# A change to a kernel

A Trainium2 kernel in raw Bass. Each change is traced through the code before it is run; then its result is given, and at the end why.

## The inputs

From the reference program:

~~~python
D_MODEL = 1024
BATCH = 1
SEQ = 512
DEPTH = 1
ATTN_HEADS = 8
HEAD_DIM = 64
ATTN_WIDTH = ATTN_HEADS * HEAD_DIM
CONV_GROUPS = 8
CONV_CH = D_MODEL - ATTN_WIDTH
MIX_WIDTH = ATTN_WIDTH + CONV_CH
IN_COLS = 3 * ATTN_WIDTH + 2 * CONV_CH
CONV_KERNEL = 31
MOBA_BLOCK = 256
MOBA_TOPK = 3
Q_CHUNK = 128
NUM_BUCKETS = 32
MAX_DISTANCE = 128
D_FF = -(-8 * D_MODEL // (3 * 256)) * 256
RMS_EPS = 1e-6
LN_EPS = 1e-5
NEG_INF = -1e30
ATTN_SCALE = HEAD_DIM ** -0.5
DEPTH_2 = 2
ROT_DIM = HEAD_DIM // 4
ROPE_THETA = 500000.0
Q_BLOCK = 128
EPS = 1e-6
FOX_HEADS = D_MODEL // (2 * HEAD_DIM)
FOX_WIDTH = FOX_HEADS * HEAD_DIM
FOX_FGATE_BIAS = 3.0
DIFF_V_DIM = 2 * HEAD_DIM
DIFF_HEADS = D_MODEL // (2 * DIFF_V_DIM)
DIFF_WIDTH = DIFF_HEADS * DIFF_V_DIM
DSA_HEADS = D_MODEL // (2 * HEAD_DIM)
DSA_NOPE = HEAD_DIM - ROT_DIM
DSA_WIDTH = DSA_HEADS * HEAD_DIM
DSA_KV_RANK = 128
IDX_HEADS = 4
IDX_DIM = 64
IDX_TOPK_MAX = 256
SB_HEADS = D_MODEL // (2 * HEAD_DIM)
D_FF_2 = 2816
def setup_inputs(seed=0):
    out = dict(first_inputs(seed))
    for name, value in second_inputs(seed + 1).items():
        if name != "x":
            out[name + "_2"] = value
    return out
def setup_inputs(seed=0):
    import zlib
    import numpy as np
    out = dict(_drawn_inputs(seed))
    spreads = {}
    factors = {'mix_norm_g': 3.44,
     'conv_ln_g': 2.782,
     'ffn_norm_g': 3.068,
     'ffn_norm_2': 2.965,
     'final_norm_2': 8.077,
     'ev_fgate_b_2': 26.624,
     'ev_subln_2': 4.281,
     'od_kv_norm_2': 8.0,
     'ffn_conv_b_2': 2.908}
    for name, (base, spread) in spreads.items():
        noise = np.random.default_rng([zlib.crc32(name.encode()), seed]).standard_normal(out[name].shape)
        drawn = base * np.exp(spread * noise) if base else spread * noise
        out[name] = __import__('jax').numpy.asarray(drawn.astype(out[name].dtype))
    for name, factor in factors.items():
        out[name] = (out[name] * factor).astype(out[name].dtype)
    return out
~~~

## The kernel

This version passes the check below. Parts that the changes do not touch are left out, as marked.

~~~python
from contextlib import ExitStack
import math
import numpy as np
import concourse.bass as bass
from concourse import mybir
F32 = mybir.dt.float32
F32R = mybir.dt.float32r
BF16 = mybir.dt.bfloat16
I32 = mybir.dt.int32
ALU = mybir.AluOpType
ACT = mybir.ActivationFunctionType
AX = mybir.AxisListType
P = 128
S = 512
D = 1024
DC = D // P
HD = 64
HEADS = 8
# ... lines 19 to 26 left out
DIFFH = 4
SCALE = HD ** -0.5
# ... lines 29 to 57 left out
FILL, LOWS = {}, {}
_f = _l = 0
for _name, _h, _k in FILLS:
    FILL[_name], LOWS[_name] = _f, _l
# ... lines 62 to 87 left out
def plan_units():
    units, n, m, k = {1: [], 2: [], 3: []}, 0, 0, 0
    for group, (t, kind, p) in enumerate((t, kind, p) for t, kind in KINDS for p in range(4)):
        m = 0 if p == 0 else m
        for qt in range(QT):
            u = Unit()
            u.t, u.kind, u.p, u.qt, u.w = t, kind, p, qt, P * (qt + 1)
            u.n, u.m, u.group, u.first, u.last = n, m, group, qt == 0, qt == QT - 1
            n, m, k = n + 1, m + 1, k + (kind != "sb")
# ... lines 97 to 103 stand in the diff
    return [UNITS[t][i:i + 16] for i in range(0, len(UNITS[t]), 16)]
SEMS = (
    "consts", "x_in", "x_in2", "pos_in", "bias_in", "rows_out", "bias_out", "fg_out", "nc_in",
    "whi", "wlo", "slab",
    "sq", "sums", "root", "rstd", "u",
    "ahi", "alo", "x",
# ... lines 110 to 117 left out
    "sc", "taken", "ex", "rc", "pr", "tr", "pt", "pv", "sb_act", "sb_dve",
    "df_e2", "df_sq", "df_sum", "df_ln", "df_root", "oev",
)
def build(nc, weights, vectors, x_in, positions, bias_rows, buckets, uk, uv,
          squares, ramp, out):
    ctx = ExitStack()
    decay_dram = nc.dram_tensor("decay_rows_scratch", (HEADS, S), F32, kind="Internal").ap()
    rows_dram = nc.dram_tensor("bias_rows_scratch", (HEADS, 640), F32, kind="Internal").ap()
    with ctx:
        def sb(name, shape, dt=F32):
            return ctx.enter_context(nc.sbuf_tensor(name, shape, dt))
        sb("to_kilobyte", [P, 224])
        xT = sb("xT", [P, DC, S])
        a_hi = sb("a_hi", [P, DC, S], F32R)
# ... lines 132 to 135 left out
        tmp = sb("tmp", [P, 6, S])
        cosT = sb("cosT", [P, S])
        sinT = sb("sinT", [P, S])
        vec = sb("vec", [P, NCOL])
        sq_f = sb("sq_f", [P, 3, P])
        causal = sb("causal", [P, 520], BF16)
        ident_b = sb("ident_b", [P, P], BF16)
        small = sb("small", [P, 16])
        stat = sb("stat", [P, 8, 4])
        sb("to_kilobyte2", [P, 208])
        ones, ident, rotm = sq_f[:, 0, :], sq_f[:, 1, :], sq_f[:, 2, :]
        tri_b = causal[:, 384:512]
        def col(name, i=0):
            return vec[:, COL[name] + i:COL[name] + i + 1]
# ... lines 150 to 154 left out
        ring1, pT1, qk1, v1, bias_t, cu, cacc, brow, bb, oh = area(
            *[(n + "1", s, d) for n, s, d in common],
            ("qk1", [P, 8, S], F32), ("v1", [P, QT, 512], F32), ("bias_t", [P, HEADS, S], F32),
            ("cu", [P, 4, PADL + S], F32), ("cacc", [P, 4, S], F32), ("brow", [HEADS, 640], F32),
            ("bb", [33, HEADS], F32), ("oh", [33, 640], F32))
        ring2, pT2, qk2, v2, ncb, cq_t = area(
            *[(n + "2", s, d) for n, s, d in common],
            ("qk2", [P, 16, S], F32), ("v2", [P, QT, 1024], F32), ("ncb", [P, HEADS, S], F32),
            ("cq_t", [P, QT, HEADS], F32))
        ring3, pT3, qk3, v3, ckv, v4, wuk, wuv, iwq, score, selm, max8 = area(
            *[(n + "3", s, d) for n, s, d in common],
            ("qk3", [P, 16, S], F32), ("v3", [P, QT, 512], F32), ("ckv", [P, S], F32),
            ("v4", [P, QT, 512], F32), ("wuk", [RANK, 4, P], F32), ("wuv", [P, 512], F32), ("iwq", [P, QT, IDXH], F32),
            ("score", [P, 3, S], F32), ("selm", [P, 4, S], BF16), ("max8", [P, 3, 8], F32))
        fg = ring2[0:HEADS, 4:7, :]
        RING = {1: ring1, 2: ring2, 3: ring3}
        PT = {1: pT1, 2: pT2, 3: pT3}
        QK = {1: qk1, 2: qk2, 3: qk3}
        V = {1: v1, 2: v2, 3: v3}
        ps = ctx.enter_context(nc.psum_tensor("ps", [P, 8, 512], F32))
        BX, BT, BO = 3, 4, 6
        KEYS = (1, 2, 3, 0)
# ... lines 177 to 182 left out
        def lanes_of(u):
            return (0,) if u.kind == "diff" else (0, 1)
        sem = {name: ctx.enter_context(nc.semaphore("s_" + name)) for name in SEMS}
# ... lines 186 to 207 left out
        def _(pool):
            def wait(name, value):
                pool.wait_ge(sem[name], value)
# ... lines 211 to 218 left out
            for h in range(HEADS):
# ... lines 220 to 238 left out
            pool.dma_start(decay_dram, fg[:, 2, :]).then_inc(sem["fg_out"], 16)
            wait("fg_out", 16)
            for h in range(HEADS):
                row = bass.AP(tensor=decay_dram.tensor, offset=h * S, ap=[[0, P], [1, S]])
# ... lines 243 to 252 stand in the diff
                                            cq_t[:, u.qt, h:h + 1], None, ALU.add).then_inc(sem["age"], 1)
                wait("age", 2 * u.m + 2)
                own = tmp[:, a:a + 2, u.w - P:u.w]
                nc.gpsimd.tensor_tensor(own, own, tri_b.unsqueeze(1).to_broadcast([P, 2, P]), ALU.add
# ... lines 257 to 264 left out
        def _(pe):
            def wait(name, value):
                pe.wait_ge(sem[name], value)
# ... lines 268 to 271 left out
            def feature_major(slot, bank, hi, lo, k0, nk, start, stop, fill=None, halves=(0, 1), at=0):
                for k in range(nk):
                    if fill is not None:
                        fill(k0 + k)
                    for half in halves:
# ... lines 277 to 281 left out
                        last = pe.matmul(dst, wl, hi[:, k0 + k, :], start=False,
                                         stop=stop and k == nk - 1)
                return last
            def token_major(slot, bank):
                for t in range(QT):
                    dst = ps[:, bank + t // 2, (t % 2) * 256:(t % 2) * 256 + 256]
                    for k in range(DC):
# ... lines 289 to 292 left out
                        last = pe.matmul(dst, al, w_hi[:, slot, c:c + 256], start=False, stop=k == DC - 1)
                return last
            def in_fill(name):
                return lambda k: wait("alo", LOWS[name] + k + 1)
            def project(name, j, fill=None, halves=(0, 1), tokens=False):
# ... lines 298 to 300 left out
                if tokens:
                    last = token_major(n % 2, bank)
                else:
                    last = feature_major(n % 2, bank, a_hi, a_lo, 0, DC, True, True, fill, halves)
                last.then_inc(sem["slab"], 1)
            def late_sum(k):
                wait("acc", 7 * LATE[k] + 7)
                pe.matmul(ps[:, BT, :], ones, tmp[:, 3, :], start=True, stop=True).then_inc(sem["sums"], 1)
            def last_out(name):
                n, o = BASE[name] + 3, PAIR[name] + 3
                slab_waits(n, o)
                for k in range(DC):
                    last = feature_major(n % 2, 2 * (o % 2), a_hi, a_lo, k, 1, k == 0, k == DC - 1, at=k)
                    last.then_inc(sem["afree" if k < DC - 1 else "slab"], 1)
# ... lines 315 to 318 left out
            def out_half(name, j, k0, fill=lambda k: None):
# ... lines 320 to 322 left out
                for k in range(k0, k0 + 4):
                    fill(k)
                    for half in range(2):
# ... lines 326 to 330 left out
                        last = pe.matmul(dst, wl, a_hi[:, k, :], start=False, stop=k == DC - 1)
                if k0:
                    last.then_inc(sem["slab"], 1)
            def out_proj(name, fill):
                wait("oev", UNITS[int(fill[-1])][-1].group + 1)
                wait("alo", LOWS[fill] + (4 if fill != "att3" else 0))
# ... lines 337 to 375 left out
            def rotate(t, r, chunk):
                if r >= 2:
                    wait("rope_t", r - 1)
                pe.matmul(ps[:, BT + r % 2, :], rotm, QK[t][:, chunk, :], start=True,
                          stop=True).then_inc(sem["rot"], 1)
            def scores(u):
# ... lines 382 to 384 left out
                for lane in range(2):
                    f = lane_rows(lane)
                    if u.kind == "dsa":
                        qq, kk = qk3[f, 4 + u.p, q], qk3[f, KEYS[u.p], 0:u.w]
                    else:
                        c = 8 if u.kind in ("diff", "sb") else 0
                        qq, kk = QK[u.t][f, c + u.p, q], QK[u.t][f, c + 4 + u.p, 0:u.w]
                    m = pe.matmul(lane_scores(u, lane), qq, kk, start=True, stop=u.kind != "sb")
                    if u.kind != "sb":
                        m.then_inc(sem["sc"], 1)
                if u.kind == "sb":
# ... lines 396 to 398 left out
            def turn(u):
                for lane in lanes_of(u):
                    diff = u.kind == "diff"
                    wait("pr", 2 * u.n + (2 if diff else lane + 1))
                    if u.n >= 1:
                        wait("pt", 2 * (u.n - 1) + (2 if diff else lane + 1))
                    e = lane_ring(u, lane)
                    for b in range(u.qt + 1):
                        m = pe.transpose(ps[:, BT + lane, b * P:(b + 1) * P], e[:, b * P:(b + 1) * P], ident)
                    m.then_inc(sem["tr"], 2 if diff else 1)
            def values(u):
                wait("pt", 2 * u.n + 2)
                if u.first and u.group >= 2:
                    wait("oev", u.group - 1)
                q = slice(u.qt * P, (u.qt + 1) * P)
                for b in range(u.qt + 1):
                    for lane in lanes_of(u):
                        h = 2 * u.p + lane
                        p = PT[u.t][:, (2 * u.n + lane) % 4, b * P:(b + 1) * P]
                        if u.kind == "diff":
                            vv, dst = v2[:, b, 512 + u.p * P:512 + (u.p + 1) * P], ps[:, BO + u.group % 2, q]
                        else:
                            vv = (v4 if u.kind == "dsa" else V[u.t])[:, b, h * HD:(h + 1) * HD]
                            dst = ps[lane_rows(lane), BO + u.group % 2, q]
                        m = pe.matmul(dst, vv, p, start=b == 0, stop=b == u.qt)
                m.then_inc(sem["pv"], 1)
# ... lines 425 to 440 left out
            def attend(run):
                n, kind = len(run), run[0].kind
                for i in range(-AHEAD, n + 4):
                    if i + AHEAD < n:
                        scores(run[i + AHEAD])
                    if 0 <= i < n:
# ... lines 447 to 453 stand in the diff
                            wait("df_ln", h)
                        pe.matmul(ps[:, BT + 1, :], ones, tmp[:, 0, :], start=True, stop=True
                                  ).then_inc(sem["df_sum"], 1)
            pe.wait_ge(sem["consts"], 32)
            for c in range(DC):
                norm_sum(0, c)
            for j in range(10):
                project("in1", j, in_fill("norm0") if j == 0 else None, tokens=j >= 8)
                if j == 0:
                    pe.wait_ge(sem["bias_in"], 32)
                    pe.matmul(ps[0:HEADS, 6, :], bb[:, :], oh[:, 0:512], start=True, stop=True)
                    pe.matmul(ps[0:HEADS, 7, 0:P], bb[:, :], oh[:, 512:640], start=True,
                              stop=True).then_inc(sem["brow_mm"], 1)
            wait("qkv", 6)
            attend(runs_of(1)[0])
            wait("taps", 4 * TAPS)
            for c in range(4):
                pe.matmul(ps[:, BT, :], ones, cacc[:, c, :], start=c == 0, stop=c == 3
                          ).then_inc(sem["ln_sum"], 1)
            wait("oev", UNITS[1][-1].group + 1)
            out_half("out1", 0, 0)
            for c in range(4):
                wait("ln_act", c + 1)
                pe.matmul(ps[:, BT + 1, :], ones, tmp[:, c, :], start=c == 0, stop=c == 3
                          ).then_inc(sem["ln_sum"], 1)
            out_half("out1", 1, 0)
            for j in range(2):
                out_half("out1", j, 4, lambda k: wait("alo", LOWS["att1"] + k - 3))
# ... lines 482 to 486 left out
            pe.matmul(ps[:, 6, 0:2], sq_f[0:HD, 0, :], small[0:HD, 0:2], start=True,
# ... lines 488 to 493 left out
            for bank, tiles in ((BT, (3, 0, 1)), (BT + 1, (5, 2, 4))):
# ... lines 495 to 503 left out
            for t in range(QT):
                m = pe.transpose(ps[:, 7, t * 8:t * 8 + 8], fg[:, 1, t * P:(t + 1) * P],
                                 sq_f[0:HEADS, 1, 0:HEADS])
# ... lines 507 to 510 left out
                    wait("qkv", QKV["in2"] + j)
                    rotate(2, r, 8 + r)
            for j in range(10, 13):
                project("in2", j, tokens=True)
# ... lines 515 to 522 stand in the diff
            def latent():
                wait("kv_sq", 1)
                wait("rtok", 2)
                pe.matmul(ps[:, 6, :], ones, tmp[:, 2, :], start=True, stop=True).then_inc(sem["kv_sum"], 1)
# ... lines 527 to 586 left out
        def _(act):
            A = nc.scalar
            def wait(name, value):
                act.wait_ge(sem[name], value)
            def split(n):
# ... lines 592 to 596 left out
                A.copy(w_hi[:, n % 2, :], raw[:, n % 2, :]).then_inc(sem["whi"], 1)
            def squares_of(k, c):
# ... lines 599 to 606 left out
                A.activation(tmp[:, c % 2, :], xT[:, c, :], ACT.Square).then_inc(sem["sq"], 1)
            def root(k):
# ... lines 609 to 612 left out
                A.activation(tmp[:, 5, :], tmp[:, 4, :], ACT.Exp, scale=-0.5).then_inc(sem["rstd"], 1)
            def parts(name, a):
                for c in range(DC):
                    wait("u", DC * a + c + 1)
                    A.copy(a_hi[:, c, :], tmp[:, 2 + c % 2, :]).then_inc(sem["ahi"], 1)
# ... lines 618 to 626 left out
            def high(name, k, c):
# ... lines 628 to 632 left out
                A.activation(a_hi[:, c, :], xT[:, c, :], ACT.Copy, scale=col("gain", DC * (3 if k == 2 else k) + c)
                             ).then_inc(sem["ahi"], 1)
# ... lines 635 to 649 left out
            def squares_twice(c):
# ... lines 651 to 653 left out
                A.activation(tmp[:, c % 2, :], xT[:, c, :], ACT.Square).then_inc(sem["sq"], 1)
                A.activation(tmp[:, 2 + 2 * (c % 2), :], xT[:, c, :], ACT.Square, scale=col("gain", DC * 2 + c)
                             ).then_inc(sem["sq3"], 1)
            def roots_twice():
# ... lines 658 to 661 left out
                A.activation(tmp[:, 0, :], tmp[:, 4, :], ACT.Exp, scale=-0.5).then_inc(sem["r23_act"], 1)
                A.activation(tmp[:, 1, :], tmp[:, 4, :], ACT.Exp, scale=-1.0).then_inc(sem["r23_act"], 1)
# ... lines 664 to 667 left out
                A.activation(tmp[:, 1, :], tmp[:, 4, :], ACT.Exp, scale=-0.5).then_inc(sem["r23_act"], 1)
# ... lines 669 to 680 left out
            def ffn_first():
                with act.Fori(0, FC // 2) as i:
                    act.preload_act_table_set("silu_and_others")
                    for j in range(2):
# ... lines 685 to 687 left out
                        A.copy(w_hi[:, n % 2, :], raw[:, n % 2, :]).then_inc(sem["whi"], 1)
# ... lines 689 to 691 left out
                        A.copy(h_hi[:, i * 2 + j, :], tmp[:, 3 + j, :]).then_inc(sem["hhi"], 1)
            def ffn_conv(name, f):
                cols = COL["ffn2" if f == 1 else "ffn3"]
                with act.Fori(0, FC // 2) as i:
                    act.preload_act_table_set("silu_and_others")
                    for j in range(2):
# ... lines 698 to 700 left out
                        A.copy(w_hi[:, n % 2, :], raw[:, n % 2, :]).then_inc(sem["whi"], 1)
                        for g in (1, 0):
# ... lines 703 to 710 left out
                            A.activation(tmp[:, 3 + j if g else 2, :], tmp[:, g, :], ACT.Identity,
                                         bias=b, scale=w).then_inc(sem["lin"], 1)
# ... lines 713 to 715 left out
                        A.copy(h_hi[:, i * 2 + j, :], tmp[:, 3 + j, :]).then_inc(sem["hhi"], 1)
            def exps(u):
                for lane in range(2):
# ... lines 719 to 721 left out
                    A.activation(e, e, ACT.Exp, bias=stat[:, slot, 0:1], scale=-1.0,
                                 accum_out=stat[:, slot, 1:2]).then_inc(sem["ex"], 1)
            def sticks(u):
                for lane in range(2):
# ... lines 726 to 728 left out
                    A.activation(tmp[:, (2 * u.m + lane) % 6, 0:u.w], lane_scores(u, lane), ACT.Sigmoid, scale=-1.0
# ... lines 730 to 734 left out
            def move(u):
                if u.n >= 2:
                    wait("pv", u.n - 1)
                for lane in lanes_of(u):
                    diff = u.kind == "diff"
                    wait("tr", 2 * u.n + (2 if diff else lane + 1))
                    A.copy(PT[u.t][:, (2 * u.n + lane) % 4, 0:u.w], ps[:, BT + lane, 0:u.w]
                           ).then_inc(sem["pt"], 2 if diff else 1)
            def out_chunk(u):
                return (4 if u.kind in ("diff", "sb") else 0) + u.p
            def attend(run):
                n, kind = len(run), run[0].kind
                ends = {i: u for i, u in enumerate(run) if u.last}
# ... lines 748 to 785 stand in the diff
            act.wait_ge(sem["consts"], 32)
            wait("rope_dve", 1)
            root(0)
# ... lines 789 to 795 left out
            A.activation(cosT[:, :], tmp[:, 1, :], ACT.Sin, bias=col("half_pi"), scale=-1.0
                         ).then_inc(sem["rope_act"], 1)
            for j in range(10):
# ... lines 799 to 807 left out
                if j >= 4:
                    wait("slab", n + 1)
                    bank = ps[:, 2 * (o % 2):2 * (o % 2) + 2, :]
                    if j < 8:
                        A.activation(qk1[:, 2 * (j - 4):2 * (j - 4) + 2, :], bank, ACT.Copy,
                                     scale=SCALE if j < 6 else 1.0).then_inc(sem["qkv"], 1)
# ... lines 814 to 817 left out
            attend(runs_of(1)[0])
            for c in range(4):
                wait("ln_dve", c + 1)
                A.activation(tmp[:, c, :], cacc[:, c, :], ACT.Square).then_inc(sem["ln_act"], 1)
            wait("ln_sum", 8)
            A.activation(tmp[:, 4, :], ps[:, BT + 1, :], ACT.Ln, bias=col("ln_eps"), scale=1.0 / 512
                         ).then_inc(sem["ln_act"], 1)
            wait("ln_act", 5)
            A.activation(tmp[:, 5, :], tmp[:, 4, :], ACT.Exp, scale=-0.5).then_inc(sem["ln_act"], 1)
            for c in range(4):
                wait("ln_dve", 5 + c)
                A.activation(tmp[:, c, :], cacc[:, c, :], ACT.Silu, bias=col("ln_b", c),
                             scale=col("ln_g", c)).then_inc(sem["ln_act"], 1)
                wait("ln_act", 7 + c)
                A.copy(a_hi[:, 4 + c, :], tmp[:, c, :]).then_inc(sem["ahi"], 1)
# ... lines 833 to 837 left out
            A.activation(small[:, 2:4], ps[:, 6, 0:2], ACT.Exp).then_inc(sem["lam_act"], 1)
            for j in range(13):
                split(BASE["in2"] + j + 2)
                if j == 0:
                    wait("fg_dve", 1)
                    A.activation(fg[:, 1, :], fg[:, 0, :], ACT.Abs).then_inc(sem["fg_act"], 1)
                    wait("fg_act", 1)
                    A.activation(fg[:, 1, :], fg[:, 1, :], ACT.Exp, scale=-1.0).then_inc(sem["fg_act"], 1)
# ... lines 846 to 853 stand in the diff
            root(5)
            for j in range(11):
                split(BASE["in3"] + j + 2)
                if j == 2:
                    wait("qkv", QKV["in3"] + 3)
                    A.activation(tmp[:, 2, :], ckv[:, :], ACT.Square).then_inc(sem["kv_sq"], 1)
                if j == 3:
                    wait("kv_sum", 1)
                    A.activation(tmp[:, 4, :], ps[:, 6, :], ACT.Ln, bias=col("eps"), scale=1.0 / RANK
                                 ).then_inc(sem["kv_root"], 1)
                    wait("kv_root", 1)
                    A.activation(tmp[:, 3, :], tmp[:, 4, :], ACT.Exp, scale=-0.5).then_inc(sem["kv_root"], 1)
# ... lines 866 to 872 left out
                if j in (5, 6):
                    for t in (2 * j - 10, 2 * j - 9):
                        wait("v_mm", t + 1)
                        A.copy(v4[:, t, :], ps[:, 6 + t % 2, :]).then_inc(sem["v_ev"], 1)
            attend(runs_of(3)[0])
            act.preload_act_table_set("natural_log_exp_and_others")
            attend(runs_of(3)[1])
# ... lines 880 to 884 left out
        def _(dve):
            Vv = nc.vector
            def wait(name, value):
                dve.wait_ge(sem[name], value)
# ... lines 889 to 894 left out
            def low(c, src, n):
                wait("ahi", n)
                Vv.tensor_tensor(a_lo[:, c, :], src, a_hi[:, c, :].bitcast(F32), ALU.subtract
                                 ).then_inc(sem["alo"], 1)
            def normed(k, name, a):
                wait("rstd", ROOT[k])
                for c in range(DC + 1):
                    if c < DC:
                        if c >= 2:
                            wait("alo", LOWS[name] + c - 1)
                        Vv.scalar_tensor_tensor(out=tmp[:, 2 + c % 2, :], in0=xT[:, c, :],
                                                scalar=col("gain", DC * k + c), in1=tmp[:, 5, :],
                                                op0=ALU.mult, op1=ALU.mult).then_inc(sem["u"], 1)
                    if c:
                        low(c - 1, tmp[:, 2 + (c - 1) % 2, :], FILL[name] + c)
            def normed_residual(k):
                wait("rstd", ROOT[k])
                for c in range(DC):
                    Vv.scalar_tensor_tensor(out=xT[:, c, :], in0=xT[:, c, :],
                                            scalar=col("gain", DC * k + c), in1=tmp[:, 5, :],
                                            op0=ALU.mult, op1=ALU.mult).then_inc(sem["x"], 1)
# ... lines 916 to 928 left out
            def low_x(name, k, c):
                wait("ahi", FILL[name] + c + 1)
                Vv.scalar_tensor_tensor(out=a_lo[:, c, :], in0=xT[:, c, :],
                                        scalar=col("gain", DC * (3 if k == 2 else k) + c),
                                        in1=a_hi[:, c, :].bitcast(F32), op0=ALU.mult, op1=ALU.subtract
                                        ).then_inc(sem["alo"], 1)
# ... lines 935 to 1031 left out
            def taps(count):
                for _ in range(count):
# ... lines 1034 to 1038 left out
                    if j == 0:
                        wait("glu", c + 1)
                        Vv.tensor_scalar(cacc[:, c, :], src, col("conv_w", c * TAPS), col("conv_b", c),
                                         ALU.mult, ALU.add).then_inc(sem["taps"], 1)
# ... lines 1043 to 1049 left out
            def move_features(name, j, dst, scale, halves=2):
# ... lines 1051 to 1054 left out
                Vv.scalar_tensor_tensor(out=dst, in0=ps[:, bank:bank + halves, :], scalar=scale, in1=rows,
                                        op0=ALU.mult, op1=ALU.mult).then_inc(sem["qkv"], 1)
            def move_tokens(name, j, v, c0):
                n, o = BASE[name] + j, PAIR[name] + j
                wait("slab", n + 1)
                bank = 2 * (o % 2)
                Vv.tensor_tensor(v[:, :, c0:c0 + 256], ps[:, bank:bank + 2, :].rearrange(
                    "p b (t c) -> p (b t) c", c=256), small[:, 8:12].unsqueeze(2).to_broadcast([P, QT, 256]),
                    ALU.mult).then_inc(sem["qkv"], 1)
            def rope(t, r, chunk):
# ... lines 1065 to 1067 left out
                Vv.tensor_tensor(sc, ps[:, BT + r % 2, :], sinT[:, :], ALU.mult).then_inc(sem["rope_t"], 1)
                Vv.tensor_tensor(x, x, cosT[:, :], ALU.mult).then_inc(sem["rope_c"], 1)
# ... lines 1070 to 1072 left out
            def taken(u):
                if u.n >= 4:
                    wait("tr", 2 * (u.n - 4) + 2)
                for lane in range(2):
                    h = 2 * u.p + lane
                    slot = (2 * u.n + lane) % 8
                    dst, src = lane_ring(u, lane), lane_scores(u, lane)
                    wait("sc", 2 * u.n + lane + 1)
                    if u.kind == "moba":
# ... lines 1082 to 1088 stand in the diff
                        wait("selm", u.qt + 1)
                        mask = selm[:, u.qt, 0:u.w]
                    Vv.tensor_tensor_reduce(out=dst, in0=src, in1=mask, scale=-1.0, scalar=3e38, op0=ALU.add,
                                            op1=ALU.min, accum_out=stat[:, slot, 0:1]).then_inc(sem["taken"], 1)
            def sb_left(u):
                t = [tmp[:, (2 * u.m + lane) % 6, 0:u.w] for lane in range(2)]
                for lane in range(2):
                    wait("sb_act", 2 * u.m + lane + 1)
                    back = t[lane][:, ::-1]
                    Vv.tensor_tensor_scan(back, back, back, 1.0, ALU.mult, ALU.bypass).then_inc(sem["sb_dve"], 1)
                for lane in range(2):
# ... lines 1100 to 1102 left out
                    Vv.tensor_tensor(e, e, t[lane][:, 1:u.w], ALU.mult).then_inc(sem["pr"], 1)
            def factors(u):
# ... lines 1105 to 1108 left out
                if u.kind != "diff":
                    for lane in range(2):
                        e = lane_ring(u, lane)
                        Vv.tensor_scalar(e, e, stat[:, a + lane, 2:3], None, ALU.mult).then_inc(sem["pr"], 1)
                    return
                e, e2 = lane_ring(u, 0), lane_ring(u, 1)
                Vv.tensor_scalar(e2, e2, stat[:, a + 1, 2:3], small[:, 5:6], ALU.mult, ALU.mult
                                 ).then_inc(sem["df_e2"], 1)
                wait("df_e2", u.m + 1)
                Vv.scalar_tensor_tensor(out=e, in0=e, scalar=stat[:, a, 2:3], in1=e2, op0=ALU.mult,
                                        op1=ALU.add).then_inc(sem["pr"], 2)
            fills = {"att1": 0, "att2": 0, "att3": 0}
            def attend(run, spare=lambda: None):
                n, kind = len(run), run[0].kind
                ends = {i: u for i, u in enumerate(run) if u.last}
# ... lines 1124 to 1157 stand in the diff
                           ).then_inc(sem["masks"], 1)
            Vv.tensor_copy(ident_b[:, :], ident)
            both = [vec[:, COL["gain"] + DC * k:COL["gain"] + DC * (k + 1)] for k in (2, 3)]
            Vv.tensor_tensor(both[1], both[0], both[1], ALU.mult).then_inc(sem["gains"], 1)
# ... lines 1162 to 1169 left out
            rope_step(Vv.tensor_scalar(ang, pos, col("freq"), None, ALU.mult))
# ... lines 1171 to 1175 left out
            rope_step(Vv.tensor_scalar(turns, ang, 1.0 / (2 * math.pi), MAGIC, ALU.mult, ALU.add))
# ... lines 1177 to 1179 left out
            for part, value in enumerate(TWO_PI):
                rope_step(Vv.scalar_tensor_tensor(out=ang, in0=turns, scalar=-value, in1=ang,
                                                  op0=ALU.mult, op1=ALU.add))
# ... lines 1183 to 1186 left out
            for j in range(10):
# ... lines 1188 to 1196 left out
                if j == 0:
                    wait("brow_mm", 1)
                    Vv.tensor_copy(brow[:, 0:512], ps[0:HEADS, 6, :]).then_inc(sem["brow_ev"], 1)
                    Vv.tensor_copy(brow[:, 512:640], ps[0:HEADS, 7, 0:P]).then_inc(sem["brow_ev"], 1)
                else:
                    taps(7)
            wait("bias_out", 16 * HEADS)
# ... lines 1204 to 1206 left out
            for c in range(4):
                Vv.scalar_tensor_tensor(out=cacc[:, c, :], in0=ps[:, BT, :], scalar=-1.0 / 512,
                                        in1=cacc[:, c, :], op0=ALU.mult, op1=ALU.add).then_inc(sem["ln_dve"], 1)
            wait("ln_act", 6)
            for c in range(4):
                wait("ln_dve", c + 1)
                Vv.tensor_tensor(cacc[:, c, :], cacc[:, c, :], tmp[:, 5, :], ALU.mult).then_inc(sem["ln_dve"], 1)
# ... lines 1214 to 1218 left out
            Vv.tensor_tensor(small[0:HD, 0:2], lam[:, 0:2], lam[:, 2:4], ALU.mult).then_inc(sem["lam_dve"], 1)
            late_down("down1", "norm3", 2)
            wait("r23_act", 3)
            Vv.tensor_tensor(tmp[:, 2, :], ps[:, BT + 1, :], tmp[:, 1, :], ALU.mult).then_inc(sem["r23_dve"], 1)
            wait("r23_act", 5)
            Vv.tensor_tensor(tmp[:, 5, :], tmp[:, 0, :], tmp[:, 1, :], ALU.mult).then_inc(sem["r23_dve"], 1)
            wait("lam_act", 1)
            Vv.tensor_tensor(small[:, 4:5], small[:, 3:4], small[:, 2:3], ALU.subtract).then_inc(sem["lam_dve"], 1)
            wait("lam_dve", 2)
            Vv.tensor_scalar(small[:, 5:6], small[:, 4:5], -LAM_INIT, None, ALU.add)
            Vv.tensor_scalar(small[:, 6:7], col("subln"), 1.0 - LAM_INIT, None, ALU.mult).then_inc(sem["lam_dve"], 1)
            wait("lam_dve", 3)
            for j in range(13):
                n, o = BASE["in2"] + j, PAIR["in2"] + j
                if j == 0:
                    wait("slab", n + 1)
                    wait("r23_dve", 2)
                    Vv.tensor_tensor(fg[:, 0, :], ps[0:HEADS, 2 * (o % 2), :], tmp[0:HEADS, 5, :], ALU.mult
                                     ).then_inc(sem["qkv"], 1)
                    wait("qkv", QKV["in2"] + 1)
                    Vv.tensor_scalar(fg[:, 0, :], fg[:, 0, :], vec[0:HEADS, COL["fgate_b"]:COL["fgate_b"] + 1],
                                     None, ALU.add).then_inc(sem["fg_ev"], 1)
                    wait("fg_ev", 1)
                    Vv.tensor_scalar(fg[:, 2, :], fg[:, 0, :], 0.0, None, ALU.min).then_inc(sem["fg_dve"], 1)
                elif j < 9:
# ... lines 1244 to 1250 stand in the diff
                    Vv.scalar_tensor_tensor(out=xT[:, c, :], in0=xT[:, c, :], scalar=col("gain", DC * 2 + c),
                                            in1=tmp[:, 0, :], op0=ALU.mult, op1=ALU.mult).then_inc(sem["x"], 1)
                if j == 8:
                    token_roots(1)
                    wait("rtok", 1)
                if j == 1:
                    wait("fg_act", 3)
                    Vv.tensor_tensor(fg[:, 2, :], fg[:, 2, :], fg[:, 1, :], ALU.subtract).then_inc(sem["fg_dve"], 1)
                    wait("fg_dve", 2)
                    Vv.tensor_tensor_scan(fg[:, 1, :], fg[:, 2, :], fg[:, 2, :], 0.0, ALU.add, ALU.bypass
                                          ).then_inc(sem["fg_dve"], 1)
                    wait("fg_dve", 3)
                    Vv.tensor_scalar(fg[:, 2, :], fg[:, 1, :], -1.0, None, ALU.mult).then_inc(sem["fg_dve"], 1)
                if 6 <= j < 10:
                    for r in (2 * (j - 6), 2 * (j - 6) + 1):
                        rope(2, r, 8 + r)
                if j == 10:
                    wait("cq_mm", 1)
# ... lines 1269 to 1276 stand in the diff
            wait("rstd", ROOT[5])
            done_top = [0]
            def top_rounds(count):
# ... lines 1280 to 1292 left out
            def index_scores():
                wait("iw_tr", 1)
                Vv.tensor_scalar(iwq[:, :, :], ps[:, 7, :].rearrange("p (t f) -> p t f", f=P)[:, :, 32:36],
                                 IDXH ** -0.5, None, ALU.mult).then_inc(sem["iw_ev"], 1)
# ... lines 1297 to 1357 left out
            for b in range(3):
                Vv.tensor_scalar(selm[:, b + 1, 0:P * (b + 2)], score[:, b, 0:P * (b + 2)], TAKEN / 2, NEG,
                                 ALU.is_gt, ALU.mult).then_inc(sem["selm"], 1)
# ... lines 1361 to 1388 left out
def pack_weights(w_in, w_out, w_gate, w_up, w_down, ev_in, ev_out, od_in, od_out, ffn_in, ffn_out):
# ... lines 1390 to 1404 left out
    halves = [np.concatenate([r(P * j, P), r(FF + P * j, P)]) for j in range(FC)]
    res += slabs(both, halves)
    down(w_down)
# ... lines 1408 to 1414 stand in the diff
    ckv, ckr, ciq, ciw, cik, sq = 512, 640, 656, 912, 916, 980
    res += slabs(od_in, [
        np.concatenate([r(ckr, 16), none(16), r(ciw, 4), none(28), r(ckr, 16), none(48), r(cik, 64), r(cik, 64)]),
# ... lines 1418 to 1422 left out
def pack_vectors(gains, conv_w, conv_b, ln_g, ln_b, ffn_w, ffn_b, subln, kv_norm, fgate_b, lams):
# ... lines 1424 to 1435 left out
    put("fgate_b", fgate_b.reshape(HEADS, 1))
    put("lam", np.stack(lams, axis=1))
    row = np.arange(P) % HD
# ... lines 1439 to 1441 left out
    for name, value in (("half_pi", math.pi / 2), ("eps", EPS), ("ln_eps", LN_EPS), ("one", 1.0)):
# ... lines 1443 to 1479 left out
~~~

## The check

Each version is built for the chip and then run in the instruction-level simulator with its race detector on. The run must end, and the outputs must be finite and agree with the reference within bounds. A version can fail by a data race, a semaphore race, a deadlock, NaN or inf, wrong values, a read of memory that it has not written, or a refusal by the build. The simulator fills memory that was never written with NaN and refuses most reads of bytes that still belong to an earlier tile.

## Change 1, to the kernel above

~~~diff
--- before.py
+++ after.py
@@ -97,7 +97,7 @@
             u.k = k
             units[t].append(u)
     return units
-KINDS = ((1, "moba"), (2, "fox"), (2, "diff"), (3, "sb"), (3, "dsa"))
+KINDS = ((1, "moba"), (2, "diff"), (2, "fox"), (3, "sb"), (3, "dsa"))
 UNITS = plan_units()
 AHEAD = 3
 def runs_of(t):
@@ -243,10 +243,10 @@
                 pool.dma_start(ncb[:, h, :], row).then_inc(sem["nc_in"], 16)
             wait("nc_in", 16 * HEADS)
             wait("cq_ev", 1)
-            for u in runs_of(2)[0]:
+            for u in runs_of(2)[1]:
                 if u.m >= 2:
                     wait("taken", 2 * (u.n - 2) + 2)
-                a = (2 * u.m) % 4
+                a = 2 + (2 * u.m) % 4
                 for lane in range(2):
                     h = 2 * u.p + lane
                     nc.gpsimd.tensor_scalar(tmp[:, a + lane, 0:u.w], ncb[:, h, 0:u.w],
@@ -447,7 +447,7 @@
                         turn(run[i])
                     if 1 <= i <= n:
                         values(run[i - 1])
-                    if kind == "diff" and 0 <= i - 3 < n and run[i - 3].last:
+                    if 0 <= i - 3 < n and run[i - 3].last and run[i - 3].kind == "diff":
                         h = run[i - 3].p
                         wait("df_sq", h + 1)
                         if h:
@@ -515,8 +515,7 @@
             wait("qkv", QKV["in2"] + 13)
             wait("rope", 8)
             wait("cq_ev", 1)
-            for run in runs_of(2):
-                attend(run)
+            attend(UNITS[2])
             out_proj("out2", "att2")
             ffn_up("up2", "norm4", 4)
             ffn_down("down2", 1, 5)
@@ -748,38 +747,37 @@
                 for i in range(-AHEAD, n + 6):
                     a = i + AHEAD
                     if a < n:
-                        if kind == "sb":
+                        if run[a].kind == "sb":
                             sticks(run[a])
                         else:
                             exps(run[a])
                     if 0 <= i < n:
                         move(run[i])
-                    if kind != "diff" and i - 2 in ends:
+                    if i - 2 in ends and ends[i - 2].kind != "diff":
                         u = ends[i - 2]
                         wait("pv", u.n + 1)
                         A.copy(a_hi[:, out_chunk(u), :], ps[:, BO + u.group % 2, :]).then_inc(sem["ahi"], 1)
-                    if kind == "diff":
-                        if i - 2 in ends:
-                            u = ends[i - 2]
-                            wait("pv", u.n + 1)
-                            if u.p:
-                                wait("df_sum", u.p)
-                            A.activation(tmp[:, 0, :], ps[:, BO + u.group % 2, :], ACT.Square
-                                         ).then_inc(sem["df_sq"], 1)
-                        if i - 4 in ends:
-                            u = ends[i - 4]
-                            wait("df_sum", u.p + 1)
-                            A.activation(tmp[:, 1, :], ps[:, BT + 1, :], ACT.Ln, bias=col("eps"),
-                                         scale=1.0 / P).then_inc(sem["df_ln"], 1)
-                            wait("df_ln", u.p + 1)
-                            if u.p:
-                                wait("oev", u.group)
-                            A.activation(tmp[:, 2, :], tmp[:, 1, :], ACT.Exp, scale=-0.5
-                                         ).then_inc(sem["df_root"], 1)
-                        if i - 6 in ends:
-                            u = ends[i - 6]
-                            wait("oev", u.group + 1)
-                            A.copy(a_hi[:, out_chunk(u), :], tmp[:, 3, :]).then_inc(sem["ahi"], 1)
+                    norms = {k: ends[i - k] for k in (2, 4, 6) if i - k in ends and ends[i - k].kind == "diff"}
+                    if 2 in norms:
+                        u = norms[2]
+                        wait("pv", u.n + 1)
+                        if u.p:
+                            wait("df_sum", u.p)
+                        A.activation(tmp[:, 0, :], ps[:, BO + u.group % 2, :], ACT.Square
+                                     ).then_inc(sem["df_sq"], 1)
+                    if 4 in norms:
+                        u = norms[4]
+                        wait("df_sum", u.p + 1)
+                        if u.p:
+                            wait("alo", LOWS["att2"] + u.p)
+                        A.activation(tmp[:, 1, :], ps[:, BT + 1, :], ACT.Ln, bias=col("eps"),
+                                     scale=1.0 / P).then_inc(sem["df_ln"], 1)
+                        wait("df_ln", u.p + 1)
+                        A.activation(tmp[:, 1, :], tmp[:, 1, :], ACT.Exp, scale=-0.5).then_inc(sem["df_root"], 1)
+                    if 6 in norms:
+                        u = norms[6]
+                        wait("oev", u.group + 1)
+                        A.copy(a_hi[:, out_chunk(u), :], tmp[:, 1, :]).then_inc(sem["ahi"], 1)
             act.preload_act_table_set("natural_log_exp_and_others")
             for c in range(DC):
                 squares_of(0, c)
@@ -846,8 +844,7 @@
                     wait("fg_act", 2)
                     A.activation(fg[:, 1, :], fg[:, 1, :], ACT.Ln, bias=vec[0:HEADS, COL["one"]:COL["one"] + 1]
                                  ).then_inc(sem["fg_act"], 1)
-            for run in runs_of(2):
-                attend(run)
+            attend(UNITS[2])
             late_phase("out2", 4)
             ffn_conv("up2", 1)
             late_down("down2", 5)
@@ -1082,7 +1079,7 @@
                         mask = bias_t[:, h, 0:u.w][:, ::-1]
                     elif u.kind == "fox":
                         wait("dec", u.m + 1)
-                        mask = tmp[:, (2 * u.m + lane) % 4, 0:u.w]
+                        mask = tmp[:, 2 + (2 * u.m + lane) % 4, 0:u.w]
                     elif u.kind == "diff":
                         mask = causal[:, S - u.w:S]
                     else:
@@ -1124,34 +1121,32 @@
                 name = f"att{run[0].t}"
                 for i in range(-AHEAD, n + 6):
                     a = i + AHEAD
-                    if a < n and kind != "sb":
+                    if a < n and run[a].kind != "sb":
                         taken(run[a])
                     if 0 <= a - 1 < n:
-                        if kind == "sb":
+                        if run[a - 1].kind == "sb":
                             sb_left(run[a - 1])
                         else:
                             factors(run[a - 1])
                     if 0 <= i < n:
                         spare()
-                    if kind != "diff" and i - 2 in ends:
+                    if i - 2 in ends and ends[i - 2].kind != "diff":
                         u = ends[i - 2]
                         fills[name] += 1
-                        c = (4 if kind == "sb" else 0) + u.p
+                        c = (4 if u.kind == "sb" else 0) + u.p
                         wait("ahi", FILL[name] + fills[name])
                         Vv.tensor_tensor(a_lo[:, c, :], ps[:, BO + u.group % 2, :],
                                          a_hi[:, c, :].bitcast(F32), ALU.subtract).then_inc(sem["oev"], 1)
-                    if kind == "diff" and i - 5 in ends:
+                    if i - 5 in ends and ends[i - 5].kind == "diff":
                         u = ends[i - 5]
                         wait("df_root", u.p + 1)
-                        if u.p:
-                            wait("alo", LOWS[name] + u.p)
-                        Vv.scalar_tensor_tensor(out=tmp[:, 3, :], in0=ps[:, BO + u.group % 2, :],
-                                                scalar=small[:, 6:7], in1=tmp[:, 2, :], op0=ALU.mult,
+                        Vv.scalar_tensor_tensor(out=tmp[:, 1, :], in0=ps[:, BO + u.group % 2, :],
+                                                scalar=small[:, 6:7], in1=tmp[:, 1, :], op0=ALU.mult,
                                                 op1=ALU.mult).then_inc(sem["oev"], 1)
-                    if kind == "diff" and i - 6 in ends:
+                    if i - 6 in ends and ends[i - 6].kind == "diff":
                         u = ends[i - 6]
                         fills[name] += 1
-                        low(4 + u.p, tmp[:, 3, :], FILL[name] + fills[name])
+                        low(4 + u.p, tmp[:, 1, :], FILL[name] + fills[name])
             dve.wait_ge(sem["consts"], 32)
             dve.wait_ge(sem["pos_in"], 32)
             Vv.tensor_copy(causal[:, :], ring1[:, 0:2, :].rearrange("p a b -> p (a b)")[:, 0:520]
@@ -1244,7 +1239,7 @@
                     move_features("in2", j, qk2[:, 2 * (j - 1):2 * (j - 1) + 2, :],
                                   SCALE if j in (1, 2, 5, 6) else 1.0)
                 else:
-                    move_tokens("in2", j, v2, 256 * (j - 9))
+                    move_tokens("in2", j, v2, 256 * ((j - 7) % 4))
                 split(n + 2)
                 if 1 <= j <= DC:
                     c = j - 1
@@ -1269,8 +1264,7 @@
                     Vv.tensor_copy(cq_t[:, :, :], ps[:, 7, 0:QT * 8].rearrange("p (t h) -> p t h", h=HEADS)
                                    ).then_inc(sem["cq_ev"], 1)
                     wait("cq_ev", 1)
-            for run in runs_of(2):
-                attend(run)
+            attend(UNITS[2])
             late_phase("out2", "norm4", 4)
             ffn_conv("up2", 1)
             late_down("down2", "norm5", 5)
@@ -1408,7 +1402,7 @@
     c = 3 * 512 + 8
     res += slabs(ev_in, [r(1536, 8)] + [r(256 * j, 256) for j in range(4)]
                  + [r(c + 256 * j, 256) for j in range(4)]
-                 + [r(1024, 256), r(1280, 256), r(c + 1024, 256), r(c + 1280, 256)])
+                 + [r(c + 1024, 256), r(c + 1280, 256), r(1024, 256), r(1280, 256)])
     res += slabs(ev_out, every)
     res += slabs(ffn_in[0], halves)
     down(ffn_out[0])
~~~

### Trace

1. The hunks, in order.
 - KINDS: track 2 becomes diff (groups 4-7, n 16-31), then fox (groups 8-11, n 32-47).
 - Pool: fox decay rows come from `runs_of(2)[1]`, in tmp 2-5 instead of 0-3.
 - PE `attend`: the df_sum test is per unit, and one call covers 32 units.
 - ACT `attend`: per-unit kinds; the diff norm uses tmp 0 and tmp 1 only, with a new `alo` wait.
 - DVE: the fox mask reads tmp 2-5; diff output goes in place in tmp 1; the tests are per unit.
 - `move_tokens` column offset `256 * ((j - 7) % 4)`, and `pack_weights` swaps the two pairs of v slabs.

2. v columns. With j = 9, 10, 11, 12 the offset is 512, 768, 0, 256. The packed order is now c+1024, c+1280, 1024, 1280, so diff v lands at 512-1023 and fox v at 0-511. `values` reads `512 + u.p * P` for diff and `h * HD` for fox. These agree.

3. Pool slots. For fox m = 0, 1, 2, `a` is 2, 4, 2, and the slice `a:a + 2` reaches 6 at most, the extent of tmp. DVE reads `2 + (2 * u.m + lane) % 4`, the same slots. For m = 2, n = 34 and the wait is taken 66, which counts unit 32 as taken. Does the early write at m = 0, 1 meet an older reader of tmp 4 or 5? Pool waits for cq_ev, incremented by DVE at j = 10. The printed DVE reads of tmp 5 stand before it, and the Trainium skill describes the VectorE queue as strict FIFO. The bodies of `rope` and `move_features` are partly left out, so only the printed uses are settled.

4. Diff scratch. Ln writes tmp 1, Exp runs in place after df_ln, DVE multiplies in place after df_root, and ACT copies after oev. `low` reads tmp 1 after ahi. Could the next group's Ln overwrite tmp 1 before `low` has read it? `wait("alo", LOWS["att2"] + u.p)` now stands before Ln and counts the previous diff lows. ACT's own copy raises the ahi for which `low` waits, so the same wait covers it. Closed.

5. Counting oev and ahi at the seam. Indices below are positions in the 32-unit run. Diff group 7 ends at 15 and its oev comes at DVE i = 20. Fox group 8 ends at 19 and its oev comes at i = 21, so 8 precedes 9. At i = 21 ACT performs the fox copy and then the diff copy; DVE performs the fox subtract and then `low`. The fills are 4 and 5 on both sides.

6. Can PE stick on oev? Group 9 starts at 20; `values` runs at PE i = 21 and waits for oev 8, from DVE i = 20. That needs df_root 4 from ACT i = 19, which needs df_sum 4 from PE i = 18. All of it is earlier, so no cycle shows in the printed lines.

7. PSUM bank BT+1 is the next place. `lanes_of` gives diff only lane 0, so a diff transpose touches `ps[:, BT + 0, ...]` and leaves BT+1 (bank 5) to df_sum. Fox uses both lanes, so `pe.transpose(ps[:, BT + lane, ...])` writes bank 5 for every fox unit. While the two runs were separate calls, a diff tail finished in PE's and ACT's loops before or after all fox units. Now the tails of groups 6 and 7 fall among fox units 16-19.

8. Question: is group 7's df_sum ordered against fox unit 18 (qt = 2, n = 34)? PE at i = 18 issues `scores(run[21])`, `turn(run[18])`, `values(run[17])`, then, because index 15 is last and diff, `wait("df_sq", 4)`, `wait("df_ln", 3)` and the matmul of `ones` into `ps[:, BT + 1, :]`. `turn(18)` has just put lane 1's three transposed blocks into columns 0-383 of that bank. Their reader is ACT's `move(run[18])`, `A.copy(PT..., ps[:, BT + lane, 0:u.w])`, at ACT i = 18. df_sq 4 comes from ACT i = 17, the branch `2 in norms` for index 15, and df_ln 3 from ACT i = 15. Both precede `move(18)`. No printed wait on pt for unit 18 stands before the matmul; `values(17)` waits only for pt 2·33+2 = 68, the move of unit 17. So PE may overwrite, and write bank 5 while ACT reads it.

9. The other direction: ACT at i = 19 does `move(run[19])` and then, for index 15, Ln from `ps[:, BT + 1, :]`. `move(19)` waits for tr 2·35+2, which follows `turn(19)`, whose lane 1 writes four blocks over all 512 columns. So on every schedule Ln reads fox probabilities rather than the sums of group 7. `turn(20)`'s lane 1 wait, pt 2·35+2 = 72, is met by `move(19)`, which precedes that Ln, so nothing holds `turn(20)`'s write away from the read either.

10. Group 6 is met earlier. It ends at index 11: df_sum at PE i = 14, Ln at ACT i = 15 after `move(15)`. PE at i = 16 runs `turn(16)` lane 1, waiting for pr 2·32+2 and pt 64. pt 64 is `move(15)`, before that Ln; pr for unit 16 comes from DVE i = 14 (`factors(run[16])`). The PE wait `df_ln` 3 comes only at i = 18. Could `scores(19)`, six lines of which are left out, hold PE back? If they wait on `taken`, the newest possible is unit 18, at DVE i = 15, and DVE's first dependence on group 6's Ln is `df_root` 3 at i = 16, after `taken(19)`. No printed line orders the transpose after the Ln read of bank 5.

11. The Trainium skill says that a TensorE write and a ScalarE read in one bank and quadrant at once are a hardware error, with no arbitration. Both accesses here span all 128 partitions of bank 5.

12. Weighing: column packing, tmp slots and counts hold where printed. Bank 5 is shared by diff sums and fox lane 1 with no wait between them, first around `turn(16)` against group 6's Ln, then at unit 18. Step 9 would also give wrong numbers at the end, but the unordered accesses come earlier in the run and the race detector is on. The forecast is a data race in PSUM.

Verdict before the run: it fails with a data race (chance of passing: 3 in 100).

### Result

The version failed with a data race.

~~~text
RaceCondition: Single-core race (core 0)
WRITE(ring2) without proper synchronization with prior op READ(ring2) that updates s_fg_out to 16, but this WRITE only waited on s_fg_out >= 0. The prior op is SDMA packets on SWDGE queue 0 (qPoolDynamic) engines 0,1,2,3,4,5,6,7 (#13 on engine 0).
Prior Instruction I-174 :  PL DMACopy wait:S[s_fg_dve]>=4 out=[dt.float32@decay_rows_scratch_set:[[512, 8], [1, 512]]] in=[dt.float32@ring2_set+3072:[[4096, 8], [1, 512]]] queue=qPoolDynamic mode=Copy oob_is_err=True cce_op=AluOpType.bypass single_packet=False ant_dge_precooked=False  update:S[s_fg_out]+=16
Current Instruction I-9578 : DVE TENSOR_TENSOR_REDUCE_ADD_MIN wait:S[s_sc]>=39 out=[dt.float32@ring2_set+3072:[[4096, 128], [1, 512]], dt.float32@stat_set+24:[[32, 128], [1, 1]]] in=[dt.float32@ps_set+1024:[[4096, 128], [1, 512]], dt.bfloat16@causal_set:[[520, 128], [1, 512]], 300000000000000000000000000000000000000, -1] isa_opcode=174 verify=True op_name=TENSOR_TENSOR_REDUCE_ADD_MIN rd1_en=True subdim=0 shape=CustomDveShape.TTSS imm2=0.0 row=1 perf_max=0 stateful=False 
~~~

## Trying a fix

The message names the DMA that reads `fg[:, 2, :]`: offset 3072 is slot 6 of `ring2`. It increments `s_fg_out`. The current DVE reduction waits for `s_sc` 39, so it is lane 0 of unit n = 19, whose ring slot is likely 38 % 8 = 6. Fox formerly came first, and its `dec` wait placed DVE behind Pool's `fg_out` wait. The new KINDS order lets diff reach the slot without that wait. DVE must itself wait for `fg_out` 16 before `attend(UNITS[2])`. Steps 8 to 10 of the trace also found bank 5 unordered at the merged seam, so it is mended too: fox unit 18's move must precede group 7's sum, and that Ln must precede `turn(19)`. ACT therefore needs Ln one iteration earlier, since `move(19)` precedes it now.

~~~diff
--- before.py
+++ after.py
@@ -403,4 +403,6 @@
                     if u.n >= 1:
                         wait("pt", 2 * (u.n - 1) + (2 if diff else lane + 1))
+                    if u.kind == "fox" and lane and u.m in (0, 3):
+                        wait("df_ln", 3 if u.m == 0 else 4)
                     e = lane_ring(u, lane)
                     for b in range(u.qt + 1):
@@ -450,4 +452,6 @@
                     if 0 <= i - 3 < n and run[i - 3].last and run[i - 3].kind == "diff":
                         h = run[i - 3].p
+                        if i < n and run[i].kind == "fox":
+                            wait("pt", 2 * run[i].n + 2)
                         wait("df_sq", h + 1)
                         if h:
@@ -758,5 +762,5 @@
                         wait("pv", u.n + 1)
                         A.copy(a_hi[:, out_chunk(u), :], ps[:, BO + u.group % 2, :]).then_inc(sem["ahi"], 1)
-                    norms = {k: ends[i - k] for k in (2, 4, 6) if i - k in ends and ends[i - k].kind == "diff"}
+                    norms = {k: ends[i - k] for k in (2, 3, 6) if i - k in ends and ends[i - k].kind == "diff"}
                     if 2 in norms:
                         u = norms[2]
@@ -766,6 +770,6 @@
                         A.activation(tmp[:, 0, :], ps[:, BO + u.group % 2, :], ACT.Square
                                      ).then_inc(sem["df_sq"], 1)
-                    if 4 in norms:
-                        u = norms[4]
+                    if 3 in norms:
+                        u = norms[3]
                         wait("df_sum", u.p + 1)
                         if u.p:
@@ -1265,4 +1269,5 @@
                                    ).then_inc(sem["cq_ev"], 1)
                     wait("cq_ev", 1)
+            wait("fg_out", 16)
             attend(UNITS[2])
             late_phase("out2", "norm4", 4)
~~~

DVE now waits until the DMA has read slot 6. At the seam `move(18)` precedes the sum, Ln runs at ACT i = 18, and `turn(19)` lane 1 waits for it. The new waits could form a cycle, but `alo` comes from DVE i = 17 and `df_sum` from PE i = 18 after `move(18)`, both without needing `turn(19)`. Left-out readers of tmp 4 and 5, and the left-out lines of `scores`, remain the main risk. A pass is likelier than not. Chance of passing: 77 in 100.

The patched version passed the check.

The pass confirms that waiting for `fg_out` on DVE cures the race; the patched version was not run on a chip. The bank 5 hunks had no failing run or test of their own. The `df_ln` 3 wait at fox `u.m` 0 adds little: `pt` of unit 31 already follows Ln. DVE can no longer start the run before the DMA ends, and PE stops for `move(18)`. The try's `dec` order guessed at a left-out increment.

## Why change 1 failed

The deciding rule, that an engine's write must be synchronized with the completion of a DMA that reads the same bytes, comes from the message. Before the change fox's `wait("dec", u.m + 1)` protected these lines, likely, as the increment is left out. The Trainium skill's architecture overview calls unsynchronised access to the same memory a real hazard. A chip is exposed to corrupted decay rows, though the DMA starts far earlier and overlap is probably rare (not run).

The trace in hindsight. The outcome was reached by a wrong cause. The deciding steps 7 to 10 concern bank 5, whereas the message names ring2. Step 12's "The forecast is a data race in PSUM" is false for this run: the reported write comes from index 3 of the run, before `turn(16)` is reached. No step tested the alias `fg` against the diff units.

The bank fault of steps 8 to 10 holds on the printed lines, but no run shows it. Step 10 rested partly on left-out `scores` lines. The patched version orders the bank: Ln now runs one iteration earlier, PE waits `pt` of unit `run[i]` before the sums where that unit is fox, and `turn` at fox `u.m` 0 and 3 waits `df_ln`. Its pass does not show that the bank would have failed without them.

To carry over. When runs are reordered, list every alias of the buffers that the newly first run writes, such as `fg` in ring2, and check which wait of the formerly first run, here `dec`, had ordered those writes after the alias's last reader, a DMA included.
